# A change to a kernel

A Trainium2 kernel in raw Bass. Each change is traced through the code before it is run; then its result is given, and at the end why.

## The inputs

From the reference program:

~~~python
D_MODEL = 1024
BATCH = 1
SEQ = 256
DEPTH = 2
N_EVEN = (DEPTH + 1) // 2
N_ODD = DEPTH // 2
EPS = 1e-6
ROPE_THETA = 10000.0
Q_BLOCK = 128
GDN_HEADS = 4
GDN_DK = 128
GDN_DV = 128
GDN_CONV = 4
GDN_CHUNK = 64
GDN_QK = GDN_HEADS * GDN_DK
GDN_V = GDN_HEADS * GDN_DV
GDN_CONV_CH = 2 * GDN_QK + GDN_V
MOBA_HEADS = 4
MOBA_DH = 128
MOBA_BLOCK = 256
MOBA_TOPK = 3
MOBA_W = MOBA_HEADS * MOBA_DH
HY_SIZES = (GDN_CONV_CH, GDN_V, GDN_HEADS, GDN_HEADS, MOBA_W, MOBA_W, MOBA_W)
HY_IN = sum(HY_SIZES)
HY_SPLITS = tuple(int(i) for i in np.cumsum(HY_SIZES)[:-1])
HY_OUT = GDN_V + MOBA_W
MLA_HEADS = 8
MLA_Q_RANK = 512
MLA_KV_RANK = 256
MLA_NOPE = 128
MLA_ROPE = 64
MLA_V = 128
MLA_IN = MLA_Q_RANK + MLA_KV_RANK + MLA_ROPE
PEER_HEADS = 8
PEER_NKEYS = 128
PEER_EXPERTS = PEER_NKEYS * PEER_NKEYS
PEER_DKEY = 256
PEER_TOPK = 16
PEER_TOK_CHUNK = 128
GRID_W = 64
HEAD_DIM = 64
ATT_Q_HEADS = 8
ATT_KV_HEADS = 2
ATT_Q_W = ATT_Q_HEADS * HEAD_DIM
HY_WIDTH = 512
HY_ORDER = 2
def setup_inputs(seed=0):
    out = dict(first_inputs(seed))
    for name, value in second_inputs(seed + 1).items():
        if name != "x":
            out[name + "_2"] = value
    return out
def setup_inputs(seed=0):
    import zlib
    import numpy as np
    out = dict(_drawn_inputs(seed))
    spreads = {}
    factors = {'norm_mix': 4.912,
     'norm_ffn': 3.372,
     'gdn_o_norm': 6.533,
     'mla_q_norm': 8.0,
     'mla_kv_norm': 8.0,
     'ln_mix_2': 3.016,
     'attn_qnorm_2': 8.0,
     'attn_knorm_2': 8.0,
     'hy_b1_2': 5.589,
     'hy_b2_2': 4.136,
     'hy_b3_2': 3.303,
     'hy_freq_2': 8.0,
     'gla_b_lr_2': 2.879,
     'gla_onorm_2': 6.891,
     'ln_x_2': 8.0,
     'ln_mem_2': 8.0,
     'x_qnorm_2': 8.0,
     'x_knorm_2': 8.0,
     'ln_mlp_2': 3.728}
    for name, (base, spread) in spreads.items():
        noise = np.random.default_rng([zlib.crc32(name.encode()), seed]).standard_normal(out[name].shape)
        drawn = base * np.exp(spread * noise) if base else spread * noise
        out[name] = jnp.asarray(drawn.astype(out[name].dtype))
    for name, factor in factors.items():
        out[name] = (out[name] * factor).astype(out[name].dtype)
    return out
~~~

## The kernel

This version passes the check below. Parts that the changes do not touch are left out, as marked.

~~~python
from contextlib import ExitStack
import concourse.bass as bass
from concourse import mybir
import numpy as np
F32 = mybir.dt.float32
F32R = mybir.dt.float32r
I32 = mybir.dt.int32
U32 = mybir.dt.uint32
ALU = mybir.AluOpType
ACT = mybir.ActivationFunctionType
AX = mybir.AxisListType.X
P = 128
T = 256
TM = T // P
D = 1024
DC = D // P
EPS = 1e-6
DEPTH = 2
NEG = -1e30
LOW = -3.0e38
GH, GC = 4, 64
# ... lines 22 to 28 left out
UV_RING, UV_W = 4, 2048
GRP = 4
def constant_tables():
# ... lines 32 to 60 left out
    tok = np.arange(T)
    where = np.stack([tok // 64, tok % 64], 0).astype(np.float32)
    row = i % 64
    ang = (where[row // 32] * f16[row % 16][:, None]).astype(np.float32)
    c["axcos"], c["axsin"] = np.cos(ang), np.sin(ang)
# ... lines 66 to 89 left out
CONST_COLS = dict(ident=P, ones=P, blk=P, upto=P, since=P, later=P, before=P, mlow=GC, mup=GC, upto_half=GC, ident_half=GC, rot128=P,
# ... lines 91 to 105 left out
def two_blocks(nc, a, upto=99):
    ctx = ExitStack()
    with ctx:
        S = Signals(nc, ctx)
        def sb(name, n, dt=F32):
            return ctx.enter_context(nc.sbuf_tensor(name, [P, n], dt))
        def two_views(name, n):
            with nc.sbuf_tensor(name, [P, n], F32) as plain:
                pass
            return plain, sb(name + "_split", n, F32R)
        ps = ctx.enter_context(nc.psum_tensor("ps", [P, 8, 512], F32))
        with nc.sbuf_tensor("big", [P, NKEY * T], F32) as big:
            pass
        ring_r = sb("ring_split", RING * RING_W, F32R)
# ... lines 120 to 135 stand in the diff
        def named(tensor, cols):
            out, o = {}, 0
            for k, n in cols.items():
                out[k] = tensor[:, o:o + n]
# ... lines 140 to 148 left out
        class Scratch:
            def __init__(self, expert_ring):
                self.at, self.more, self.end = 0, 0, UV_RING * UV_W if expert_ring else 0
            def get(self, n, dt=None):
# ... lines 153 to 155 left out
                else:
                    assert self.more + n <= self.end, (self.at, self.more, n)
                    v = uvr[:, self.more:self.more + n]
# ... lines 159 to 165 left out
        TE, VE, SE, GE, SP = nc.tensor, nc.vector, nc.scalar, nc.gpsimd, nc.sync
# ... lines 167 to 187 left out
        mm = TE.matmul
        before = {}
# ... lines 190 to 192 left out
        def plan(name, src, kc, n, rows=P, pieces=None):
            weights.append((name, src, kc, n, rows, pieces))
        def weights_in(i):
            return 16 * sum(len(w[5] or [0]) for w in weights[i % RING:i + 1:RING])
        def next_weight(name):
            i = use[0]
            assert weights[i][0] == name, (weights[i][0], name)
# ... lines 200 to 222 left out
            for i in list(weight_done):
                if weight_done[i] is None:
                    weight_done[i] = next(weight_done[j] for j in range(i + 1, use[0]) if weight_done[j])
# ... lines 226 to 232 stand in the diff
            if kc > DC:
                return [(slice(0, kc // 2), slice(0, n)), (slice(kc // 2, kc), slice(0, n))]
            if kc * n <= RING_W // 2:
                return [(slice(0, kc), slice(0, n))]
            return [(slice(0, kc), slice(0, n // 2)), (slice(0, kc), slice(n // 2, n))]
# ... lines 238 to 242 left out
        def high_part(p, like):
            return high_place[p % 2][:, 0:like.free_size()].rearrange("p (c n) -> p c n", c=like.shape[1])
        def next_piece(i, part):
# ... lines 246 to 248 left out
            w_low = piece(p, ring_r)
            return p, high_part(p, w_low), w_low
        def next_slot(name):
            i = use[0]
            assert weights[i][0] == name, (weights[i][0], name)
# ... lines 254 to 257 left out
        def split_steps(name, x_high, x_low, kc, ncols, pool, reader, first=None, arriving=None):
            c, b, left = 0, None, max(1, ncols // P)
            while c < left:
                i = next_slot(name)
                by_chunks = kc > DC
                for half, part in enumerate(slot_pieces(i)):
                    p, w_high, w_low = next_piece(i, part)
                    width = min(P, w_low.shape[2])
                    blocks = range(0, w_low.shape[2], P)
                    if first and c == 0 and list(w_low.shape[1:]) == [DC, 2 * P]:
                        b = acquire(pool)
                        def with_high(group):
                            TE.wait_ge(S["norm_high"], S.nth(TE, "norm_high"))
                            for k in group:
                                for n0 in blocks:
                                    out = ps[:, b, 2 * n0:2 * n0 + T]
                                    mm(out, w_high[:, k, n0:n0 + P], x_high[:, k, :], start=(k == 0 and n0 == 0),
                                       stop=False, skip_group_check=True)
                                    mm(out, w_low[:, k, n0:n0 + P], x_high[:, k, :], start=False, stop=False,
                                       skip_group_check=True)
                        def with_low(k0):
                            TE.wait_ge(S[first], S.nth(TE, first))
                            for k in (k0, k0 + 1):
                                for n0 in blocks:
                                    m = mm(ps[:, b, 2 * n0:2 * n0 + T], w_high[:, k, n0:n0 + P], x_low[:, k, :],
                                           start=False, stop=(k == DC - 1), skip_group_check=True)
# ... lines 284 to 290 left out
                        for k in range(0 if arriving else DC):
                            if k % 2 == 0:
                                TE.wait_ge(S[first], S.nth(TE, first))
                            for n0 in blocks:
                                m = three_passes(ps[:, b, 2 * n0:2 * n0 + T], w_high[:, k, n0:n0 + P],
                                    w_low[:, k, n0:n0 + P], x_high[:, k, :], x_low[:, k, :],
                                    start=(k == 0 and n0 == 0), stop=(k == DC - 1), skip_group_check=True)
# ... lines 298 to 300 left out
                    for n0 in blocks:
                        if c % 2 == 0 and not (by_chunks and half):
                            b = acquire(pool)
                        for kk in range(w_low.shape[1]):
# ... lines 305 to 309 left out
                            wh, wl = w_high[:, kk, n0:n0 + width], w_low[:, kk, n0:n0 + width]
# ... lines 311 to 322 left out
                    else:
                        assert c % 2 == 0 or c == left
# ... lines 325 to 328 left out
        def paired_steps(name, x_pairs, kc, ncols, pool, reader, first):
            for c in range(ncols // P):
                i = next_slot(name)
                b = acquire(pool)
                for half, part in enumerate(slot_pieces(i)):
                    p, w_high, w_low = next_piece(i, part)
                    for kk in range(kc // 2):
# ... lines 336 to 338 left out
                        mm(ps[:, b, :], w_high[:, kk, :], x_pairs[:, k, :, :], start=(k == 0), stop=False,
                           skip_group_check=True)
                        m = mm(ps[:, b, 0:T], w_low[:, kk, :], x_pairs[:, k, 0, :], start=False, stop=(k == kc - 1),
                               skip_group_check=True)
# ... lines 343 to 352 left out
        def split_tm_steps(name, x_high, x_low, ncols, pool, reader):
            c = 0
            while c < ncols:
                i = next_slot(name)
                for half, part in enumerate(slot_pieces(i)):
                    p, w_high, w_low = next_piece(i, part)
                    kc, n = w_low.shape[1], min(T, w_low.shape[2])
                    for n0 in range(0, w_low.shape[2], n):
                        b = acquire(pool)
                        cols = slice(n0, n0 + n)
                        for t in range(TM):
                            tok, out = slice(t * P, (t + 1) * P), ps[:, b, t * n:(t + 1) * n]
                            for k in range(kc):
                                mm(out, x_high[:, k, tok], w_high[:, k, cols], start=(k == 0), stop=False)
                                mm(out, x_high[:, k, tok], w_low[:, k, cols], start=False, stop=False)
                                m = mm(out, x_low[:, k, tok], w_high[:, k, cols], start=False, stop=(k == kc - 1))
# ... lines 369 to 371 left out
                    c += w_low.shape[2]
# ... lines 373 to 383 left out
        def split_high():
            p = split_at["high"]
            split_at["high"] += 1
# ... lines 387 to 391 left out
            SE.activation(high_part(p, w), w, ACT.Copy).then_inc(S["w_high"], 1)
        def split_low():
            p = split_at["low"]
            split_at["low"] += 1
            VE.wait_ge(S["w_high"], p + 1)
            w = piece(p, big)
            VE.tensor_tensor(piece(p, ring_r), w, high_part(p, w).bitcast(F32), ALU.subtract)\
                .then_inc(S["w_split"], 1)
        def split_x_act(src, x_high, ready=None, per=2):
            for c in range(0, src.shape[1], 2):
                if ready:
                    SE.wait_ge(S[ready], S.nth(SE, ready, per))
                SE.activation(x_high[:, c:c + 2, :], src[:, c:c + 2, :], ACT.Copy).then_inc(S["x_high"], 1)
        def split_x_dve(src, x_low, x_high):
            for c in range(0, src.shape[1], 2):
                VE.wait_ge(S["x_high"], S.nth(VE, "x_high"))
                VE.tensor_tensor(x_low[:, c:c + 2, :], src[:, c:c + 2, :], x_high[:, c:c + 2, :].bitcast(F32),
                                 ALU.subtract).then_inc(S["x_split"], 1)
# ... lines 410 to 426 left out
        def evict_act(dst, func=ACT.Copy, frees="act_freed", scale=1.0, n=1):
# ... lines 428 to 435 left out
        def pairs(m, lo=0, hi=None):
            hi = hi or m.shape[1]
            return [m[:, c:min(c + 2, hi), :] for c in range(lo, hi, 2)]
# ... lines 439 to 449 left out
        def norm_squares(src, sq):
            SE.activation(sq, src, ACT.Square).then_inc(S["squares"], 1)
            SE.wait_ge(S["squares"], S.nth(SE, "squares"))
        def norm_act(src, sq, rs, ngroups, mean):
            norm_squares(src, sq)
# ... lines 455 to 466 left out
        eps_col = small[:, 0:1]
# ... lines 468 to 477 left out
        def norm_begun_pe(sq):
            norm_bank.append(acquire("act"))
            for c in range(DC - 2):
                if c % 2 == 0:
                    TE.wait_ge(S["squares"], S.nth(TE, "squares"))
                mm(ps[:, norm_bank[0], 0:T], C["ones"], sq[:, c, :], start=(c == 0), stop=False, skip_group_check=True)
        def norm_ended_pe(sq):
            b = norm_bank.pop()
            TE.wait_ge(S["squares"], S.nth(TE, "squares"))
            for c in (DC - 2, DC - 1):
                m = mm(ps[:, b, 0:T], C["ones"], sq[:, c, :], start=False, stop=(c == DC - 1), skip_group_check=True)
# ... lines 489 to 512 left out
        def shifted_norm_dve(rs, scale, shift, x_low, x_high):
            norm_dve()
            for c in range(DC + 2):
# ... lines 516 to 518 left out
                if c >= 2:
# ... lines 520 to 523 left out
                    VE.scalar_tensor_tensor(out=x_low[:, u, :], in0=h[:, u, :], scalar=shift[:, u:u + 1],
                        in1=x_high[:, u, :].bitcast(F32), op0=ALU.add, op1=ALU.subtract).then_inc(S[signal], 1)
                    if u % 2 == 0:
                        VE.wait_ge(S[signal], S.nth(VE, signal))
        def norm_split_dve(rs, scale, x_low, x_high):
            norm_dve()
            for c in range(0, DC + 2, 2):
# ... lines 531 to 534 left out
                if c >= 2:
                    VE.wait_ge(S["norm_high"], S.nth(VE, "norm_high", 2 if c == 2 else 1))
                    VE.wait_ge(S["h_part"], S.nth(VE, "h_part", 2))
                    u = slice(c - 2, c)
                    VE.tensor_tensor(x_low[:, u, :], h[:, u, :], x_high[:, u, :].bitcast(F32), ALU.subtract)\
# ... lines 540 to 573 left out
        def x_complete(name="x_new"):
            VE.tensor_copy(small[:, 1:2], small[:, 0:1]).then_inc(S[name], 1)
# ... lines 576 to 624 left out
        def exps_act(i, p, st, scale, raw=None):
            SE.wait_ge(S["row_max"], S.nth(SE, "row_max"))
            for t in range(TM):
                signal = "exps" if t else "act_step"
                src = p[i % 2][:, t, :] if raw is None else raw[:, t, :]
                SE.activation(p[i % 2][:, t, :], src, ACT.Exp, scale=scale,
# ... lines 631 to 727 left out
        def plan_cols(name, w, lo, hi):
# ... lines 729 to 866 left out
        def mod_sp():
            mod = a["mod_w"][0].rearrange("(c p) n -> p c n", p=P)
            SP.wait_ge(S["roots_ready"], 2)
            for p in range(HMOD):
                if p >= LATE:
                    SP.wait_ge(S["mod_sum"], p - LATE + 1)
# ... lines 873 to 896 left out
        def mod_cols_act(seg):
            c = 16 + DC * seg
            SE.activation(modv[:, c:c + DC], take("act")[:, 0:DC], ACT.Copy).then_inc(S["mod_part"], 1)
            SE.wait_ge(S["mod_part"], S.nth(SE, "mod_part"))
        def mod_dve(L, lo, hi):
            VE.wait_ge(S["mod_part"], EARLY + (hi - lo) // 2)
# ... lines 903 to 931 left out
        def reduced_dve(dst, ang, shift, turns, name):
            VE.tensor_scalar(turns, ang, 1 / TWO_PI, shift / TWO_PI, ALU.mult, ALU.add).then_inc(S["dve_step"], 1)
            VE.wait_ge(S["dve_step"], S.nth(VE, "dve_step"))
            VE.tensor_scalar(turns, turns, MAGIC, MAGIC, ALU.add, ALU.subtract).then_inc(S["dve_step"], 1)
# ... lines 936 to 1046 left out
        def hybrid_pe():
# ... lines 1048 to 1089 left out
            for lhs, rhs, name in ((z.k, z.k, "kk_out"), (z.k, z.q, "kk_out")):
                b = acquire("dve")
                for n, m_, g in blocks:
                    for w, rows in enumerate(halves):
                        tok = slice(m_ * P + GC * w, m_ * P + GC * w + GC)
# ... lines 1095 to 1207 left out
        def hybrid_act():
# ... lines 1209 to 1222 left out
            def qkv_in(i):
                t = take("act").rearrange("p (c n) -> p c n", n=T)
                SE.activation(z.pad[:, 2 * i:2 * i + 2, 4:260], t, ACT.Copy).then_inc(S["act_step"], 1)
# ... lines 1226 to 1283 left out
            for r in range(ROUNDS):
                k = 1 if r == ROUNDS - 1 else 2
                got = [take("act") for _ in range(k)]
                for t, dst in zip(got, (z.N, z.NT)):
                    SE.activation(dst, t.rearrange("p (g n) -> p g n", g=8), ACT.Copy).then_inc(S["powers"], 1)
# ... lines 1289 to 1324 left out
        def hybrid_dve():
# ... lines 1326 to 1392 left out
            VE.tensor_tensor(split8(z.decT), t, lastdim(gcv[:, :, 0:4], GC), ALU.subtract).then_inc(S["gate_sums"], 1)
# ... lines 1394 to 1417 left out
            VE.tensor_copy(small[:, 1:2], small[:, 0:1]).then_inc(S["n_ready"], 1)
# ... lines 1419 to 1440 left out
            for r in range(ROUNDS):
                VE.tensor_tensor(z.inv, z.inv, tile8(), ALU.add).then_inc(S["inverse_part"], 1)
                VE.wait_ge(S["inverse_part"], S.nth(VE, "inverse_part"))
                VE.tensor_scalar(small[:, 2:3], small[:, 0:1], 1.0, None, ALU.mult).then_inc(S["inverse"], 1)
# ... lines 1445 to 1455 left out
            VE.tensor_scalar(small[:, 2:3], small[:, 0:1], 1.0, None, ALU.mult).then_inc(S["state_ready"], 1)
            VE.wait_ge(S["state_ready"], S.nth(VE, "state_ready"))
            def new_values(c):
                m_, r0 = c // 2, GC * (c % 2)
                rows = slice(r0, r0 + GC)
                t = take("dve").rearrange("p (h d) -> p h d", h=GH)
                VE.tensor_tensor(z.vnew[rows], z.u[rows, 4 * m_:4 * m_ + 4, :], t[rows],
                    ALU.subtract).then_inc(S["v_new"], 1)
                VE.wait_ge(S["v_new"], S.nth(VE, "v_new"))
            def next_state(c):
# ... lines 1466 to 1468 left out
                VE.tensor_scalar(small[:, 2:3], small[:, 0:1], 1.0, None, ALU.mult).then_inc(S["state_ready"], 1)
# ... lines 1470 to 1512 left out
        def latent_angles_dve(step):
# ... lines 1514 to 1521 left out
            if step == 0:
# ... lines 1523 to 1527 left out
                scalars(n, n, MAGIC, MAGIC, ALU.add, ALU.subtract)
# ... lines 1529 to 1531 left out
            elif step == 2:
                scalars(n, r, 1 / TWO_PI, 0.25, ALU.mult, ALU.add)
                scalars(n, n, MAGIC, MAGIC, ALU.add, ALU.subtract)
# ... lines 1535 to 1545 left out
        def tables_back_sp():
            SP.wait_ge(S["q_rotated"], 1)
            for name in ("axsin", "zpos"):
                lo = list(CONST_COLS).index(name)
                cols = slice(sum(list(CONST_COLS.values())[:lo]), sum(list(CONST_COLS.values())[:lo + 1]))
                SP.dma_start(consts[:, cols], a["consts"][:, cols]).then_inc(S["tables_back"], 16)
        def mla_places():
# ... lines 1553 to 1565 left out
            assert r.at <= SCR_N
            low = lambda lo, n: rest_r[:, lo * T:(lo + n) * T].rearrange("p (c n) -> p c n", n=T)
# ... lines 1568 to 1570 left out
        def mla_pe():
# ... lines 1572 to 1619 left out
            def values(i):
                TE.wait_ge(S["probs_turned"], turned[i])
                causal_values_pe(z.v, slice(i * P, (i + 1) * P), z.pt[i % 2])
# ... lines 1623 to 1686 left out
        def mla_dve():
# ... lines 1688 to 1720 left out
            def pair_low(g):
                pair = slice(2 * g, 2 * g + 2)
# ... lines 1723 to 1742 left out
        def peer_places():
# ... lines 1744 to 1759 left out
            assert tail[0] <= NKEY * T
            at = AFTER_EXPERTS
            z.chosen = []
            for _ in range(TM):
                z.chosen.append([g16(uvr[:, at + 128 * k:at + 128 * (k + 1)]) for k in range(3)])
                at += 384
# ... lines 1766 to 1776 stand in the diff
        NG = T // GRP
        EXPED, TURNED, GATED = 48, 52, 56
        h_kept = slice(256, 256 + DC * T)
        h_high = consts_r[:, h_kept]
        h_low_all = ht_r[:]
        parts_of = lambda v: v.rearrange("p (c n) -> p c n", n=T)
        hot_pair = [hot[:, k * 1024:(k + 1) * 1024].rearrange("p (w t n) -> p w t n", w=2, n=P) for k in range(HOTS)]
        prod_high = [hot_r[:, k * T:(k + 1) * T] for k in range(PRODUCTS)]
# ... lines 1785 to 1791 stand in the diff
        MOD_LAG = 4
# ... lines 1793 to 1804 stand in the diff
            return S[f"expert_in_{s}"], 16 * (per_layer * L + e // EXPERTS + 1)
        def three_passes(out, w_high, w_low, x_high, x_low, start, stop, **kw):
            mm(out, w_high, x_high, start=start, stop=False, **kw)
            mm(out, w_high, x_low, start=False, stop=False, **kw)
            return mm(out, w_low, x_high, start=False, stop=stop, **kw)
# ... lines 1810 to 1815 left out
        def peer_pe(L):
# ... lines 1817 to 1832 left out
                if b in freed_by:
                    TE.wait_ge(S[freed_by[b][0]], freed_by[b][1])
            base = u_base[L] = acquired["act"]
            def products(j):
# ... lines 1837 to 1843 stand in the diff
                                     h_low_all[:, t], start=(c == 0), stop=(c == DC - 1))
                m.then_inc(S["tile_for_act"], 1)
            def gates(n):
                TE.wait_ge(S["hot_ready"], NG * L + n + 1)
# ... lines 1848 to 1873 left out
            def outputs(m_):
                e = NKEY + m_
                TE.wait_ge(S["v_split"], NKEY * L + m_ + 1)
                TE.wait_ge(S["product_split"], NKEY * L + m_ + 1)
                p_high, p_low = prod_high[m_ % PRODUCTS], prod_low[m_ % PRODUCTS]
                for t in range(TM):
# ... lines 1880 to 1888 stand in the diff
                if L == DEPTH - 1 and m_ in NET_PE:
                    net_pe(0, NET_PE.index(m_))
                if L == 0 and m_ >= MOD_LAG and (m_ - MOD_LAG) % SEG == SEG - 1 and m_ - MOD_LAG < 7 * SEG:
                    seg = (m_ - MOD_LAG) // SEG
# ... lines 1893 to 1912 left out
        def peer_act(L):
# ... lines 1914 to 1918 left out
                evict_act([dst], frees="peer_q_in")
                if i + 2 < HP // 2:
                    split_high()
            def weight_high(e):
# ... lines 1923 to 1929 stand in the diff
            weight_high(2)
            base = taken["act"]
            def activations(j):
                SE.wait_ge(S["tile_for_act"], base + j + 1)
# ... lines 1934 to 1938 left out
            def scale_hot(n):
                SE.wait_ge(S["hot_raw"], NG * L + n + 1)
                for t in range(GRP):
                    v = hot_pair[n % HOTS][:, 1, t, :]
                    m = SE.activation(v, v, ACT.Copy, scale=by_token[:, 2, n * GRP + t:n * GRP + t + 1])
                m.then_inc(S["hot_ready"], 1)
            def product_high(m_):
                if m_ >= PRODUCTS:
                    SE.wait_ge(S["experts_used"], NKEY * L + m_ - PRODUCTS + 1)
                SE.activation(prod_high[m_ % PRODUCTS], chunks[:, m_, :], ACT.Copy).then_inc(S["product_high"], 1)
            ones = C["ones"].unsqueeze(1).to_broadcast([P, TM, P])
            for j in range(NKEY):
                activations(j)
                weight_high(j + HIGHS)
# ... lines 1953 to 1956 left out
                if j < PEER_TAIL - GATED:
                    SE.activation(chunks[:, GATED + j, :].rearrange("p (m n) -> p m n", m=TM), ones, ACT.Copy)\
# ... lines 1959 to 1968 left out
            for m_ in range(HIGHS, NKEY):
# ... lines 1970 to 1975 left out
                if L == DEPTH - 1 and m_ in NET_ACT:
# ... lines 1977 to 1980 left out
            for n in range(2):
                SE.activation(sums[:, n, :], ps[:, 4 + n, :], ACT.Copy).then_inc(S["sums_left"], 1)
        def top16(vals, val16, idx16, n):
            for r in range(2):
                o = slice(8 * r, 8 * r + 8)
# ... lines 1986 to 1995 left out
        def peer_dve(L):
# ... lines 1997 to 2001 left out
            VE.tensor_copy(small[:, 1:2], small[:, 0:1]).then_inc(S["expert_ring_free"], 1)
# ... lines 2003 to 2010 left out
            for t in range(TM):
# ... lines 2012 to 2039 left out
                VE.tensor_tensor(gate, z.top, z.top[:, :, 0:1].to_broadcast([P, PEER_H, 16]),
                    ALU.subtract).then_inc(S[signal], 1)
# ... lines 2042 to 2086 left out
            for b in range(4):
                signal = "sums_cleared" if b == 3 else "dve_step"
                VE.memset(ps[:, 4 + b, :], 0.0).then_inc(S[signal], 1)
                VE.wait_ge(S[signal], S.nth(VE, signal))
# ... lines 2091 to 2097 stand in the diff
                                 ALU.subtract).then_inc(S["product_split"], 1)
            for j in range(GATED + NG, NKEY):
                apply_gelu(j)
                if j >= NKEY - HIGHS:
                    v_low(j - NKEY + HIGHS)
            for m_ in range(HIGHS, NKEY):
# ... lines 2104 to 2106 left out
                if L == DEPTH - 1 and m_ in NET_DVE:
# ... lines 2108 to 2138 left out
            VE.tensor_copy(small[:, 1:2], small[:, 0:1]).then_inc(S["x_new"], 1)
            VE.wait_ge(S["x_new"], S.nth(VE, "x_new"))
        def peer_sp(L):
            uv = a["peer_uv"][L].rearrange("j p n -> p j n")
            mod = [a["mod_w"][k].rearrange("(c p) n -> p c n", p=P) for k in range(2)]
            SP.wait_ge(S["expert_ring_free"], S.nth(SP, "expert_ring_free"))
            def mod_in(p):
                if p >= 2:
                    SP.wait_ge(S["mod_sum"], HMOD + p - 1)
                k, seg = (1, p // DC) if p < 6 * DC else (0, 5)
                SP.dma_start(mod_piece[p % 2], mod[k][:, p % DC, seg * D:(seg + 1) * D])\
                    .then_inc(S[f"mod_in_{p % 2}"], 16)
            for e in range(NE):
                j = e - EXPERTS
                if 0 <= j < NKEY:
                    SP.wait_ge(S["tile_for_act"], u_base[L] + j + 1)
# ... lines 2155 to 2161 stand in the diff
                    SP.dma_start(consts[:, h_kept], a["consts"][:, h_kept]).then_inc(S["consts_back"], 16)
                    if L == 0:
                        mod_in(0)
                        mod_in(1)
                m_ = e - NKEY - EXPERTS - MOD_LAG
                if L == DEPTH - 1 and m_ + MOD_LAG == NET_LOAD:
                    SP.wait_ge(S["product_split"], NKEY * L + 3 * RING_W // T)
                    load_weight(net_slot[0])
                if L == 0 and m_ >= 0 and m_ % 2 == 0 and m_ // 2 + 2 < NMOD:
                    mod_in(m_ // 2 + 2)
            SP.wait_ge(S["product_split"], NKEY * L + 3 * RING_W // T)
# ... lines 2173 to 2179 stand in the diff
        def close_act():
            for c in range(0, DC, 2):
                SE.wait_ge(S["sums_read"], S.nth(SE, "sums_read"))
                SE.activation(zm.sq[:, c:c + 2, :], x[:, c:c + 2, :], ACT.Square).then_inc(S["squares"], 1)
# ... lines 2184 to 2186 left out
        def close_dve():
            block_norm_dve(zm.rs, V["final_norm"], out=x, name="dve_step")
            VE.tensor_copy(small[:, 1:2], small[:, 0:1]).then_inc(S["x_new"], 1)
            VE.wait_ge(S["x_new"], S.nth(VE, "x_new"))
        def load_weight(i):
            kc, n = weights[i][2:4]
            if i - RING >= 0 and i - RING in weight_done:
                SP.wait_ge(S[weight_done[i - RING][0]], weight_done[i - RING][1])
            if weights[i][5] is None:
                dst = ring_slot(i)[:, 0:kc * n].rearrange("p (c n) -> p c n", c=kc)
                SP.dma_start(dst, weights[i][1]).then_inc(S[f"weights_in_{i % RING}"], 16)
            else:
                for r0, nr, c0, nc_, part in weights[i][5]:
# ... lines 2200 to 2202 left out
                    SP.dma_start(dst, part).then_inc(S[f"weights_in_{i % RING}"], 16)
        def tables_sp():
            SP.wait_ge(S["experts_used"], NKEY * DEPTH)
            SP.dma_start(hyc, a["hyena_tables"]).then_inc(S["tables_in"], 16)
        def ones_sp():
            SP.dma_start(consts[:, 0:2 * P], a["consts"][:, 0:2 * P]).then_inc(S["ones_in"], 16)
        def x_sp():
            SP.dma_start(x, a["xT"].rearrange("(c p) n -> p c n", p=P)).then_inc(S["x_in"], 16)
        def inputs_sp():
            for dst, src in ((consts[:, 2 * P:], a["consts"][:, 2 * P:]),
# ... lines 2213 to 2215 left out
                SP.dma_start(dst, src).then_inc(S["inputs_in"], 16)
        def windows_sp():
            SP.wait_ge(S["mix_split"], 4)
            SP.dma_start(hyc[:, 2048:4096], a["hyena_tables"][:, 2048:4096]).then_inc(S["tables_in"], 16)
        hyc = uvr[:, 0:4096]
# ... lines 2221 to 2224 left out
        def second_places():
# ... lines 2226 to 2229 left out
            after_norm = (r.at, r.more)
            z.ya, z.yb, z.yc = r.mat(4), r.mat(4), r.mat(4)
            after_y = (r.at, r.more)
            z.F = r.get(4096).rearrange("p (o w k n) -> p o w k n", o=2, w=2, k=2)
            z.sinv = r.get(8)
            after_f = (r.at, r.more)
            back = lambda to: rewind(r, to)
            z.h1, z.h2, z.ang, z.turns, z.net = (uvr[:, 6144 + T * k:6144 + T * (k + 1)] for k in range(5))
            z.P, z.Q, z.A = (r.get(2048).rearrange("p (m o n) -> p m o n", m=TM, o=2) for _ in range(3))
            halves = lambda v: [v[:, 0:512], v[:, 512:1024]]
            row = lambda m: big[:, SCR + after_norm[0] + 1024 * m:SCR + after_norm[0] + 1024 * m + 1024]
            z.fb, z.mags = [halves(row(0)), halves(row(1))], [halves(row(2)), halves(r.get(1024))]
            at = lambda lo, n: big[:, SCR + lo:SCR + lo + n]
            parts = lambda v: v.rearrange("p (c n) -> p c n", n=T)
            tokens = lambda v: v.rearrange("p (m n) -> p m n", m=TM)
# ... lines 2245 to 2253 left out
            z.u0, z.u12 = parts(at(u_at, 1024)), parts(uvr[:, 6144:8192])
            z.u = [z.u0[:, c, :] for c in range(4)] + [z.u12[:, c, :] for c in range(8)]
            z.go = parts(at(u_at + 1024, 1024))
            assert u_at + 2048 <= SCR_N
# ... lines 2258 to 2279 left out
            split_at_ = lambda lo, n: rest_r[:, lo:lo + n].rearrange("p (c n) -> p c n", n=T)
# ... lines 2281 to 2283 left out
            z.mn, z.mn_low = parts(uvr[:, 6144:8192]), parts(uvr_r[:, 6144:8192])
            z.mn_high, z.mem_rs = split_at_(SCR_N - 2048, 2048), z.rs6[:, 5:6, :]
            assert base + 7168 <= SCR_N - 2048
# ... lines 2287 to 2294 left out
            z.h_high = parts(uvr_r[:, 4096:4096 + DC * T])
            z.relu = [parts(uvr[:, 6144 + i * 512:6144 + (i + 1) * 512]) for i in range(2)]
            z.act = [parts(uvr[:, 7168 + i * 512:7168 + (i + 1) * 512]) for i in range(2)]
# ... lines 2298 to 2303 left out
        def open_dve():
            VE.tensor_copy(small[:, 1:2], small[:, 0:1]).then_inc(S["places_free"], 1)
# ... lines 2306 to 2310 left out
        def net_pe(L, k):
# ... lines 2312 to 2321 left out
            lhs, rhs = ((w[0:33, FT:FT + 64], C["zpos"][0:33, :]),
                        (w[0:64, FT + 64:FT + 128], z.h1[0:64, :]))[k]
# ... lines 2324 to 2326 left out
        def net_act(L, k):
# ... lines 2328 to 2330 left out
            SE.activation((z.h1, z.h2)[k][0:64, :], z.ang[0:64, :], ACT.Sin).then_inc(S["net_ready"], 1)
            SE.wait_ge(S["net_ready"], S.nth(SE, "net_ready"))
        def net_dve(L, k):
            z = z2
            if k == 0:
                VE.memset(z.h2[64:65, :], 1.0).then_inc(S["dve_step"], 1)
# ... lines 2337 to 2341 left out
            VE.tensor_scalar(z.net[0:64, :], ps[0:64, b, 0:T], V[("hy_b1", "hy_b2")[k]][0:64, L:L + 1],
                V["hy_freq"][0:64, 2 * L + k:2 * L + k + 1], ALU.add, ALU.mult).then_inc(S["net_out"], 1)
            VE.wait_ge(S["net_out"], S.nth(VE, "net_out"))
            reduced_dve(z.ang[0:64, :], z.net[0:64, :], 0.0, z.turns[0:64, :], "net_angles")
        def filter_pe(L):
# ... lines 2347 to 2349 left out
            for o in range(2):
                if o == 1:
                    block_norm_pe(z.sq)
                for t, n in ((0, 2 * o), (0, 2 * o + 1), (1, 2 * o), (1, 2 * o + 1)):
                    b = acquire("dve")
                    mm(ps[:, b, :], z.h2[0:65, t * P:(t + 1) * P], w[0:65, n * 512:(n + 1) * 512], start=True,
# ... lines 2356 to 2360 left out
            for o in range(2):
                TE.wait_ge(S["filter_ready"], S.nth(TE, "filter_ready", 4))
                for part, src in ((0, z.P), (1, z.Q)):
                    for k in range(2):
                        b = acquire("act")
                        for t in range(TM):
                            m = mm(ps[:, b, :], h_fwd[:, t, part * T + k * P:part * T + (k + 1) * P], src[:, t, o, :],
# ... lines 2368 to 2402 left out
        def filter_dve(L):
# ... lines 2404 to 2410 left out
            for o in range(2):
                for t in range(TM):
# ... lines 2413 to 2418 left out
                    VE.tensor_tensor(z.Q[:, t, o, :], b, f, ALU.subtract).then_inc(S["filter_ready"], 1)
# ... lines 2420 to 2457 left out
        def mixers_pe(L):
# ... lines 2459 to 2479 left out
            def values(g, pt):
                b = acquire("dve")
                cols = slice(64 * (g // 2), 64 * (g // 2) + 64)
# ... lines 2483 to 2492 left out
            net = decay_slot[L]
            w_net = ring_slot(net)[:, DECAY:DECAY + 256]
            def logits():
                TE.wait_ge(S["lr_in"], expected["lr_in"])
                TE.wait_ge(S[f"weights_in_{net % RING}"], weights_in(net))
# ... lines 2498 to 2504 left out
                last_use(net, ("logits", expected["logits"]))
            for o in range(2):
# ... lines 2507 to 2528 left out
                for part in range(2):
                    TE.wait_ge(S["y_spectrum"], S.nth(TE, "y_spectrum"))
                    for b, c0 in zip(pair, (0, 2)):
                        for c in (c0, c0 + 1):
                            for k in range(2):
                                m = mm(ps[:, b, (c - c0) * T:(c - c0 + 1) * T], z.Y[:, part, k, c * P:(c + 1) * P],
                                       h_inv[:, 2 * part + k, :], start=(part == 0 and c == c0 and k == 0),
                                       stop=(part == 1 and k == 1), skip_group_check=True)
# ... lines 2537 to 2578 left out
            for d in range(2):
                for odd in ((1, 0) if d == 0 else (0, 1)):
                    b = acquire("dve")
                    rows = slice(64 * odd, 64 * odd + 64)
# ... lines 2583 to 2615 left out
        def mixers_act(L):
# ... lines 2617 to 2635 left out
            def between(i):
# ... lines 2637 to 2644 left out
                else:
                    SE.wait_ge(S["lr_ones"], S.nth(SE, "lr_ones"))
                    t = take("act")
                    SE.activation(z.lr[0:16, :], t[0:16, 0:T], ACT.Copy).then_inc(S["act_step"], 1)
                    SE.wait_ge(S["act_step"], S.nth(SE, "act_step"))
                    SE.activation(z.lr[32:48, :], t[32:48, 0:T], ACT.Copy).then_inc(S["lr_in"], 1)
# ... lines 2651 to 2710 left out
            for j in range(4):
                SE.wait_ge(S["mixed"], S.nth(SE, "mixed"))
                pair = slice(2 * j, 2 * j + 2)
                SE.activation(z.mix_high[:, pair, :], z.mix[:, pair, :], ACT.Copy).then_inc(S["mix_high"], 1)
                SE.wait_ge(S["mix_high"], S.nth(SE, "mix_high"))
        def mixers_dve(L):
# ... lines 2717 to 2743 left out
            def conv_tap(j, lo, hi):
                for c in range(lo, hi):
                    src = z.pad[:, c, j:j + T]
                    if j == 0:
                        VE.tensor_scalar(z.u[c], src, w[:, c, 0:1], None, ALU.mult).then_inc(S["dve_step"], 1)
# ... lines 2749 to 2751 left out
                VE.wait_ge(S["dve_step"], S.nth(VE, "dve_step", hi - lo))
            def between(i):
# ... lines 2754 to 2758 left out
                if i == 5:
                    VE.tensor_copy(small[:, 1:2], small[:, 0:1]).then_inc(S["conv_in"], 1)
# ... lines 2761 to 2775 left out
            for o in range(2):
# ... lines 2777 to 2787 left out
                VE.tensor_tensor(z.Y[:, 1], z.t1, z.Y[:, 1], ALU.subtract).then_inc(S["y_spectrum"], 1)
# ... lines 2789 to 2804 left out
                if o == 0:
# ... lines 2806 to 2808 left out
                    VE.tensor_tensor(z.lg, z.lg, z.e, ALU.subtract).then_inc(S["dve_step"], 1)
# ... lines 2810 to 2855 left out
            VE.tensor_scalar(small[:, 2:3], small[:, 0:1], 1.0, None, ALU.mult).then_inc(S["gla_states"], 1)
# ... lines 2857 to 2865 left out
            VE.tensor_copy(small[:, 1:2], small[:, 0:1]).then_inc(S["mem_ready"], 1)
# ... lines 2867 to 2899 left out
        def split_x_mix(z):
            for j in range(4):
                VE.wait_ge(S["mix_high"], S.nth(VE, "mix_high"))
                pair = slice(2 * j, 2 * j + 2)
                VE.tensor_tensor(z.mix_low[:, pair, :], z.mix[:, pair, :], z.mix_high[:, pair, :].bitcast(F32),
                                 ALU.subtract).then_inc(S["mix_split"], 1)
# ... lines 2906 to 3123 left out
        def mlp_act(L):
            z = z2
            block_norm_act(z.sq, z.rs, "residual_in", split_high)
            for group in PAIRS_AFTER_TWO:
                SE.wait_ge(S["h_part"], S.nth(SE, "h_part", len(group)))
                part = slice(group[0], group[-1] + 1)
                SE.activation(z.h_high[:, part, :], h[:, part, :], ACT.Copy).then_inc(S["norm_high"], 1)
            split_high()
            for p in range(2, 2 * NF + 2):
# ... lines 3133 to 3136 left out
                if p - 2 < NF:
# ... lines 3138 to 3145 left out
                    SE.activation(z.act_high[:, 2 * i:2 * i + 2, :], z.act[i % 2], ACT.Copy).then_inc(S["act_high"],
# ... lines 3147 to 3192 left out
        for L in range(DEPTH):
# ... lines 3194 to 3233 left out
        def _(dve):
            VE.memset(small[:, 0:2], EPS).then_inc(S["dve_step"], 1)
            VE.wait_ge(S["dve_step"], S.nth(VE, "dve_step"))
            VE.memset(small[:, 2:8], 0.0).then_inc(S["inputs_ready"], 1)
# ... lines 3238 to 3252 left out
            VE.tensor_copy(small[:, 1:2], small[:, 0:1]).then_inc(S["x_final"], 1)
# ... lines 3254 to 3317 left out
~~~

## The check

Each version is built for the chip and then run in the instruction-level simulator with its race detector on. The run must end, and the outputs must be finite and agree with the reference within bounds. A version can fail by a data race, a semaphore race, a deadlock, NaN or inf, wrong values, a read of memory that it has not written, or a refusal by the build. The simulator fills memory that was never written with NaN and refuses most reads of bytes that still belong to an earlier tile. The race detector takes semaphore waits and drains, with what follows from them, as order. Queue order serves between TensorE's matmuls and transposes, except in the row-tile case below; on another engine it does not order a compute instruction's write after an earlier compute instruction's read, whatever the distance. It also counts as data races, when nothing orders them, two engines on one PSUM bank and 32-partition quadrant, reads included; two matmuls from different row tiles of one tiling mode into one bank and quadrant; and two Pool instructions in which different Q7 cores both read or both write the same 16 partitions, the cores being counted from each operand's start partition. A wait on an engine's compute instruction covers its earlier compute instructions. Most reads of SBUF or PSUM bytes last written under another tensor's name are refused, padding included.

## Change 1, to the kernel above

~~~diff
--- before.py
+++ after.py
@@ -120,16 +120,19 @@
         rest_r = sb("rest_split", NKEY * T - RING * RING_W, F32R)
         NORM_W = DC * T + 6 * T
         SPLIT_W = D_FF // P * T
-        uvr, uvr_r = two_views("uvr", UV_RING * UV_W)
+        uvr, uvr_r = two_views("uvr", UV_RING * UV_W + 64)
         xt, xt_r = two_views("xt", DC * T)
+        sb("phase_of_low", 16)
         ht, ht_r = two_views("ht", DC * T)
-        high, high_r = two_views("high", 2 * D)
-        sel = high[:, 0:3 * T]
+        sb("phase_of_high", 24)
+        high, high_r = two_views("high", 2 * D + 24)
+        sb("phase_of_hot", 24)
         hot, hot_r = two_views("hot", 2 * 2 * GRP * P)
+        sb("phase_of_consts", 8)
         consts, consts_r = two_views("consts_sb", sum(CONST_COLS.values()))
         vecs = sb("vecs_sb", sum(VEC_COLS.values()))
         modv = sb("modv", 2 * 48)
-        small = sb("small", 256)
+        small = sb("small", 64)
         pos_in = sb("pos_in", T, I32)[:]
         x = xt[:].rearrange("p (c t) -> p c t", t=T)
         h = ht[:].rearrange("p (c t) -> p c t", t=T)
@@ -226,7 +229,7 @@
         pieces = []
         piece_done = {}
         steps_used = [0]
-        high_place = [hot_r[:], high_r[:]]
+        high_place = [hot_r[:], high_r[:, 0:2 * D]]
         split_at = {"high": 0, "low": 0}
         def slot_pieces(i):
             kc, n = weights[i][2:4]
@@ -1766,11 +1769,11 @@
             z.gates = [z.chosen[t][2] for t in range(TM)]
             z.sum = uvr[:, at:at + 8]
             z.by_token = uvr[:, at + 8:at + 8 + 3 * T].rearrange("p (w t) -> p w t", w=3)
-            assert at + 8 + 3 * T <= UV_RING * UV_W
+            assert at + 8 + 3 * T <= UV_RING * UV_W + 64
             return z
         PEER_TAIL = 88
         EXPERTS, HIGHS, PRODUCTS, HOTS, TILES = 5, 3, 4, 2, 3
-        AFTER_EXPERTS = 6 * D
+        AFTER_EXPERTS = 6 * D + 64
         zp = peer_places()
         chunks = big[:].rearrange("p (j t) -> p j t", t=T)
         by_token = zp.by_token
@@ -1785,7 +1788,13 @@
         prod_low = [hot_r[:, 1024 + k * T:1024 + (k + 1) * T] for k in range(PRODUCTS)]
         sums = hot[:].rearrange("p (b n) -> p b n", n=512)
         sum_banks = (4, 6, 5, 7)
-        experts_high = [high_r[:, 0:D], high_r[:, D:2 * D], uvr_r[:, EXPERTS * D:(EXPERTS + 1) * D]]
+        LOW_PHASE = ((0, 4, 8, 20, 28), (2, 4, 12, 16, 18))
+        HIGH_PHASE = ((0, 4, 24), (12, 24, 36))
+        def high_places(L):
+            h0, h1, h2 = HIGH_PHASE[L]
+            return [high_r[:, h0:h0 + D], high_r[:, D + h1:2 * D + h1],
+                    uvr_r[:, EXPERTS * D + h2:(EXPERTS + 1) * D + h2]]
+        experts_high = [high_places(L) for L in range(DEPTH)]
         iota_ps = ps[:, 7, 0:P]
         NMOD = 7 * DC
         SEG = 16
@@ -1793,12 +1802,16 @@
         AHEAD = 4
         mod_piece = [uvr[:, AFTER_EXPERTS + s * D:AFTER_EXPERTS + (s + 1) * D] for s in range(2)]
         mod_sum = [ht[:, s * D:(s + 1) * D] for s in range(2)]
-        def expert(e):
-            return uvr[:, e % EXPERTS * D:(e % EXPERTS + 1) * D]
-        def expert_low(e):
-            return uvr_r[:, e % EXPERTS * D:(e % EXPERTS + 1) * D]
-        def expert_high(e):
-            return experts_high[e % HIGHS]
+        def expert_at(L, e):
+            s = e % EXPERTS
+            lo = s * D + LOW_PHASE[L][s]
+            return slice(lo, lo + D)
+        def expert(L, e):
+            return uvr[:, expert_at(L, e)]
+        def expert_low(L, e):
+            return uvr_r[:, expert_at(L, e)]
+        def expert_high(L, e):
+            return experts_high[L][e % HIGHS]
         def expert_in(L, e):
             s = e % EXPERTS
             per_layer = len(range(s, 2 * NKEY, EXPERTS))
@@ -1837,7 +1850,7 @@
                 TE.wait_ge(S["u_split"], NKEY * L + j + 1)
                 if j >= 4:
                     TE.wait_ge(S["gelu_taken"], NKEY * L + j - 3)
-                w_low, w_high = expert_low(j), expert_high(j)
+                w_low, w_high = expert_low(L, j), expert_high(L, j)
                 for c in range(DC):
                     e, t = slice(c * P, (c + 1) * P), slice(c * T, (c + 1) * T)
                     m = three_passes(ps[:, (base + j) % 4, 0:T], w_high[:, e], w_low[:, e], h_high[:, t],
@@ -1880,9 +1893,9 @@
                     tok = slice(t * P, (t + 1) * P)
                     for n in range(2):
                         f, out = slice(n * 512, (n + 1) * 512), ps[:, 4 + 2 * t + n, :]
-                        mm(out, p_high[:, tok], expert_high(e)[:, f], start=False, stop=False, skip_group_check=True)
-                        mm(out, p_high[:, tok], expert_low(e)[:, f], start=False, stop=False, skip_group_check=True)
-                        m = mm(out, p_low[:, tok], expert_high(e)[:, f], start=False, stop=False, skip_group_check=True)
+                        mm(out, p_high[:, tok], expert_high(L, e)[:, f], start=False, stop=False, skip_group_check=True)
+                        mm(out, p_high[:, tok], expert_low(L, e)[:, f], start=False, stop=False, skip_group_check=True)
+                        m = mm(out, p_low[:, tok], expert_high(L, e)[:, f], start=False, stop=False, skip_group_check=True)
                 m.then_inc(S["experts_used"], 1)
             for m_ in range(NKEY):
                 outputs(m_)
@@ -1923,7 +1936,7 @@
                 SE.wait_ge(*expert_in(L, e))
                 if e >= NKEY + HIGHS:
                     SE.wait_ge(S["experts_used"], NKEY * L + e - HIGHS - NKEY + 1)
-                SE.activation(expert_high(e), expert(e), ACT.Copy).then_inc(S["expert_high"], 1)
+                SE.activation(expert_high(L, e), expert(L, e), ACT.Copy).then_inc(S["expert_high"], 1)
             weight_high(0)
             weight_high(1)
             evict_act([z.sc[:, t, g:g + 4, :] for t in range(TM) for g in range(0, HP, 4)], frees="key_scores", n=8)
@@ -2091,7 +2104,7 @@
             def v_low(m_):
                 e = NKEY + m_
                 VE.wait_ge(S["expert_high"], NE * L + e + 1)
-                VE.tensor_tensor(expert_low(e), expert(e), expert_high(e).bitcast(F32), ALU.subtract)\
+                VE.tensor_tensor(expert_low(L, e), expert(L, e), expert_high(L, e).bitcast(F32), ALU.subtract)\
                     .then_inc(S["v_split"], 1)
                 VE.wait_ge(S["product_high"], NKEY * L + m_ + 1)
                 VE.tensor_tensor(prod_low[m_ % PRODUCTS], chunks[:, m_, :], prod_high[m_ % PRODUCTS].bitcast(F32),
@@ -2155,7 +2168,7 @@
                 elif j >= NKEY:
                     SP.wait_ge(S["experts_used"], NKEY * L + j - NKEY + 1)
                 src = uv[:, e, 0:D] if e < NKEY else uv[:, e - NKEY, D:2 * D]
-                SP.dma_start(expert(e), src).then_inc(expert_in(L, e)[0], 16)
+                SP.dma_start(expert(L, e), src).then_inc(expert_in(L, e)[0], 16)
                 if e == NKEY + EXPERTS - 1:
                     SP.wait_ge(S["gates_out"], NG * (L + 1))
                     SP.wait_ge(S["gelu_taken"], NKEY * (L + 1))
@@ -2173,7 +2186,7 @@
         def peer_pool(L):
             for j in range(NKEY):
                 GE.wait_ge(S["expert_high"], NE * L + j + 1)
-                GE.tensor_tensor(expert_low(j), expert(j), expert_high(j).bitcast(F32), ALU.subtract)\
+                GE.tensor_tensor(expert_low(L, j), expert(L, j), expert_high(L, j).bitcast(F32), ALU.subtract)\
                     .then_inc(S["u_split"], 1)
         def close_pe():
             block_norm_pe(zm.sq)
~~~

### Trace

1. The hunks in order.
   - Allocations: `uvr` grows by 64 columns and `high` by 24. Padding tensors of 16, 24, 24 and 8 columns are added. `small` drops from 256 to 64 columns. The name `sel` goes.
   - `high_place[1]` becomes `high_r[:, 0:2 * D]`.
   - The bound in `peer_places` rises by 64, and `AFTER_EXPERTS` moves from 6144 to 6208.
   - `LOW_PHASE`, `HIGH_PHASE` and `high_places(L)` are new, and `experts_high` becomes a list per layer.
   - `expert`, `expert_low` and `expert_high` take `L`, with start columns shifted per slot.
   - The callers follow: PE products and outputs, ACT `weight_high`, DVE `v_low`, the SP load, and the Pool split. No semaphore, count or PSUM bank changes.

2. Space per partition. Added columns: 64 + 16 + 24 + 24 + 24 + 8 = 160. Removed: 192. The net is 32 fp32 columns fewer, 128 bytes, so the sum does not grow. The padding tensors are never read. `two_views` still makes both views of equal width, and each padding tensor is allocated between pairs, not inside one.

3. Does `small` at 64 columns still hold its users? The printed uses lie in columns 0 to 8, among them `VE.memset(small[:, 0:2], EPS)` and `VE.memset(small[:, 2:8], 0.0)`. Further users, and any user of `sel`, would be in lines left out. Nothing printed breaks.

4. `high_place[1]`: `high_part` takes `[:, 0:like.free_size()]`, and the new slice is again 2048 columns wide, as before. This closes.

5. Ranges above `AFTER_EXPERTS`. In `peer_places`, `at` runs 6208 + 2·384 = 6976; `z.sum` takes 6976:6984; `by_token` ends at 6984 + 768 = 7752, below 8256. `mod_piece` takes 6208:7232 and 7232:8256, exactly the end of `uvr`. All are in bounds.

6. The two places in `high`. For L = 0: 0:1024 and 1028:2052. For L = 1: 12:1036 and 1048:2072. The width is 2072, so both fit, and within each layer they are disjoint.

7. The five low slots, `lo = s * D + LOW_PHASE[L][s]`.
   - L = 0: 0:1024, 1028:2052, 2056:3080, 3092:4116, 4124:5148.
   - L = 1: 2:1026, 1028:2052, 2060:3084, 3088:4112, 4114:5138.
   The phases never fall from one slot to the next, so the low slots are disjoint among themselves.

8. Is the third high place, which also lies in `uvr`, clear of slot 4 below it? It starts at `EXPERTS * D + h2`.
   - L = 1: 5120 + 36 = 5156, ending at 6180. Slot 4 ends at 5138, so this is clear.
   - L = 0: 5120 + 24 = 5144, ending at 6168. Slot 4 ends at 4096 + 28 + 1024 = 5148.
   Columns 5144 to 5147 therefore belong to both, on all 128 partitions, 16 bytes each. Before the change slot 4 ended at 5120, exactly where the high place began.

9. Does some wait order the users of those four columns in layer 0? The first trips:
   - SP issues e = 0 to 4 after one wait on `expert_ring_free`. For these `j = e - EXPERTS` is negative, so no further wait applies. The DMA for e = 4 writes 4124:5148, under `uvr`, and counts on `expert_in_4`.
   - ACT runs `weight_high(2)`. Its wait is `SE.wait_ge(*expert_in(L, e))`, which for e = 2 is the semaphore `expert_in_2`. Place 2 % 3 = 2 makes it write 5144:6168.
   
   Both write 5144:5148. `expert_in_2` says nothing about the e = 4 DMA: that is a later transfer on another semaphore. The Trainium skill's DMA page says that two DMAs through one engine are not ordered and that the completion semaphore is the ordering available. No printed wait has SP hold e = 4 until `expert_high` counts 3, nor ACT hold `weight_high(2)` until `expert_in_4`. An omitted peer ACT line might delay ACT in time, but ordering it after e = 4 would need a wait from which that load's completion follows, and in the printed scheme ACT's own wait on `expert_in_4` comes only through `weight_high(4)`, two experts later. The two writes stand unordered.

10. Further meetings of the same columns. `weight_high(4)`, issued at j = 1, reads `expert(0, 4)` over 4124:5148 under `uvr`, while its last four columns may have been written under `uvr_r` by `weight_high(2)`. Pool's split of e = 4 writes `expert_low(0, 4)` there, while PE reads `expert_high(0, 2)` for product 2. Pool waits only for `expert_high` to reach 5, not for product 2. In the middle, e = 14 uses slot 4 and place 2 at once, so ACT copies 4124:5148 into a range that overlaps its own input. Values would suffer too, but the write pair in step 9 comes earlier.

11. Does the shift also meet the filter network's places? In `second_places`, `z.h1` starts at `uvr[:, 6144...]` and was not moved. In layer 1 the third high place reaches 6180, so 6144:6180 is shared. `net_act` writes `z.h1[0:64, :]`, and `if L == DEPTH - 1 and m_ in NET_PE:` calls the network inside the output loop, while expert highs are still in use. The exact `m_` values are left out, so the order there is not settled; it would in any case come a layer later.

12. The remaining hunks. The callers pass their own parameter `L`, and each reader and writer pair computes the same slice. Shapes remain `[128, 1024]`, and starts are whole fp32 columns, which the Trainium skill's SBUF page requires only to be element-aligned. Pool's operands stay in SBUF. Each Q7 core keeps its own partitions. `hyc` loads wait for `experts_used` to reach its total. These close.

13. Weighing. The build finds bounds, names and space in order as far as printed. The shared four columns in layer 0 are certain from the constants and involve a DMA write and an ACT write with no wait between them, on any schedule. The refusal of a read under the other name at `weight_high(4)` and spoiled values lie behind it; the layer 1 overlap lies further on. The forecast is a data race between the load of expert 4 and `weight_high(2)`.

Verdict before the run: it fails with a data race (chance of passing: 3 in 100).

### Result

The version failed with a data race.

~~~text
RaceCondition: Single-core race (core 0)
WRITE(uvr_split) without proper synchronization with prior op WRITE(uvr) that updates expert_in_4 to 16, but this WRITE only waited on expert_in_4 >= 0. The prior op is SDMA packets on HWDGE queue of SP (qSPDynamicHW) engines 0,1,2,3,4,5,6,7,8,9,10,11,12,13,14,15 (#58 on engine 0).
Prior Instruction I-36140 :  SP DMACopy out=[dt.float32@uvr_set+4124:[[8256, 128], [1, 1024]]] in=[dt.float32@peer_uv_set+1048576:[[2048, 128], [1, 1024]]] queue=qSPDynamicHW mode=Copy oob_is_err=True cce_op=AluOpType.bypass single_packet=False ant_dge_precooked=True  update:S[expert_in_4]+=16
Current Instruction I-24374 : ACT Activation wait:S[expert_in_2]>=16 out=[dt.float32r@uvr_split_set+5144:[[8256, 128], [1, 1024]]] in=[dt.float32@uvr_set+2056:[[8256, 128], [1, 1024]], 0, 1, 0] func=ActivationFunctionType.Copy  update:S[expert_high]++1
~~~

## Trying a fix

Step 8 found it, and step 9 the missing order: SP's `expert_in_4` DMA writes 4124:5148, ACT's `weight_high(2)` writes 5144:6168 after `expert_in_2`. A repair must end the overlap: phase 28 starts the high place at 5148. Step 11's slip, 6180 against `z.h1` at 6144, needs mending too.

~~~diff
--- before.py
+++ after.py
@@ -1790,5 +1790,5 @@
         sum_banks = (4, 6, 5, 7)
         LOW_PHASE = ((0, 4, 8, 20, 28), (2, 4, 12, 16, 18))
-        HIGH_PHASE = ((0, 4, 24), (12, 24, 36))
+        HIGH_PHASE = ((0, 4, 28), (12, 24, 36))
         def high_places(L):
             h0, h1, h2 = HIGH_PHASE[L]
@@ -2248,5 +2248,5 @@
             after_f = (r.at, r.more)
             back = lambda to: rewind(r, to)
-            z.h1, z.h2, z.ang, z.turns, z.net = (uvr[:, 6144 + T * k:6144 + T * (k + 1)] for k in range(5))
+            z.h1, z.h2, z.ang, z.turns, z.net = (uvr[:, 6144 + T * k:6144 + T * (k + 1)] for k in (3, 1, 2, 3, 4))
             z.P, z.Q, z.A = (r.get(2048).rearrange("p (m o n) -> p m o n", m=TM, o=2) for _ in range(3))
             halves = lambda v: [v[:, 0:512], v[:, 512:1024]]
~~~

In layer 0 the place becomes 5148:6172, clear of slot 4 and of 6208. `z.h1` shares 6912:7168 with `z.turns`, clear of 6180: ACT's sine follows DVE's last use of `z.turns`, and the next `z.turns` write follows the matmul reading `z.h1`. No space or count grows. The risk is left-out lines of the network, users of `small` beyond column 64, or another neighbour of the shifted places; a pass is more likely than not. Chance of passing: 77 in 100.

The patched version passed the check.

The run confirms that starting the place at 5148 cures the race, with no wait added and the change kept; the patched version was not run on a chip. Its phase is 28 instead of 24. Lowering slot 4's phase to 24 would also part the two. No run tested the `z.h1` hunk alone, so its need is unproven, and the forecast's order between `z.h1` and `z.turns` rested partly on left-out lines.

## Why change 1 failed

The rule that decides is the Trainium skill's DMA page: a DMA's own completion semaphore gives the order, so ACT's wait on `expert_in_2`, the semaphore of an earlier load, covers nothing of the later load of expert 4, which wrote columns 5144 to 5147 as `weight_high(2)` did. Before the change slot 4 ended at 5120, exactly where the high place began, and disjoint columns needed no wait.

A chip would be harmed (not run). By the code, expert 14 uses slot 4 and place 2 together, so Pool's low part lands on the first four columns of the high part that PE multiplies.

The trace in hindsight. Step 8 decided the case with 5148 against 5144, and step 9 named the same two instructions as the message. Recounted, the slots, places and the 128 bytes saved in step 2 hold, as does step 10's meeting of slot 4 and place 2 at e = 14.

Step 3 rested on left-out users of `small` and `sel`; the patched version keeps both edits and passes, so that doubt is settled for this check. Step 11 left open the overlap of `z.h1` with layer 1's third place, columns 6144 to 6180. The patched version does not have it, since `z.h1` now shares the columns of `z.turns`. Whether that overlap alone would fail was not run.

To carry over. When buffers that share one tensor get shifted starts, compute start and end of every neighbour for each layer, those used by later phases included, because ranges that met exactly before may have no wait between them.
